# A change to a kernel

A Trainium2 kernel in Tile. Each change is traced through the code before it is run; then its result is given, and at the end why.

## The inputs

From the reference program:

~~~python
D_MODEL = 2048
BATCH = 1
SEQ = 256
DEPTH = 1
ALPHA = (2.0 * DEPTH) ** 0.25
BETA = (8.0 * DEPTH) ** -0.25
LN_EPS = 1e-5
RMS_EPS = 1e-5
SSD_D_INNER = 2 * D_MODEL
SSD_HEAD_DIM = 64
SSD_N_HEADS = SSD_D_INNER // SSD_HEAD_DIM
SSD_N_GROUPS = 8
SSD_HEADS_PER_GROUP = SSD_N_HEADS // SSD_N_GROUPS
SSD_D_STATE = 128
SSD_CONV_W = 4
SSD_CONV_DIM = SSD_D_INNER + 2 * SSD_N_GROUPS * SSD_D_STATE
SSD_CHUNK = 128
GLA_N_HEADS = 4
GLA_D_KEY = D_MODEL // 2
GLA_D_VALUE = D_MODEL
GLA_HEAD_K = GLA_D_KEY // GLA_N_HEADS
GLA_HEAD_V = GLA_D_VALUE // GLA_N_HEADS
GLA_GATE_RANK = 16
GLA_GATE_NORMALIZER = 16.0
GLA_CHUNK = 64
D_FF = 4 * D_MODEL
IN_SPLIT_SIZES = (SSD_D_INNER, SSD_CONV_DIM, SSD_N_HEADS, GLA_D_KEY, GLA_D_KEY, GLA_D_VALUE, GLA_D_VALUE, GLA_GATE_RANK, D_MODEL, D_MODEL)
D_IN_PROJ = SSD_D_INNER + SSD_CONV_DIM + SSD_N_HEADS + 2 * GLA_D_KEY + 2 * GLA_D_VALUE + GLA_GATE_RANK + 2 * D_MODEL
kernel_name = 'hybrid_ssd_gla_deepnorm'
~~~

The reference program's inputs, by name, type and shape:

~~~text
x: float32 [1, 256, 2048]
w_in: float32 [1, 2048, 20560]
ssd_conv_w: float32 [1, 4, 6144]
ssd_conv_b: float32 [1, 6144]
ssd_dt_bias: float32 [1, 64]
ssd_A_log: float32 [1, 64]
ssd_D: float32 [1, 64]
ssd_norm_w: float32 [1, 4096]
gla_gk_w: float32 [1, 16, 1024]
gla_gk_b: float32 [1, 1024]
gla_norm_w: float32 [1, 512]
w_ssd_branch: float32 [1, 4096, 2048]
w_gla_branch: float32 [1, 2048, 2048]
gate_bias: float32 [1, 2, 2048]
w_out: float32 [1, 2048, 2048]
ln1_g: float32 [1, 2048]
ln1_b: float32 [1, 2048]
w_up: float32 [1, 2048, 8192]
w_down: float32 [1, 8192, 2048]
ln2_g: float32 [1, 2048]
ln2_b: float32 [1, 2048]
~~~

## The kernel

This version passes the check below.

~~~python
from collections import deque
from contextlib import ExitStack
import numpy as np
import concourse.bass as bass
import concourse.tile as tile
from concourse import mybir
from concourse.masks import make_identity
from concourse._compat import with_exitstack
F32 = mybir.dt.float32
F32R = mybir.dt.float32r
AF = mybir.ActivationFunctionType
ALU = mybir.AluOpType
PSUM = bass.MemoryType.PSUM
DRAM = bass.MemoryType.DRAM
P = 128
T = 256
D = 2048
KT = D // P
ALPHA = 2.0 ** 0.25
EPS = 1e-5
NG = 8
NH = 4
NF_G = 6
NF_S = 7
C_Z, C_XS, C_B, C_C, C_DT = 0, 4096, 8192, 9216, 10240
C_Q, C_K, C_V, C_G, C_LR = 10304, 11328, 12352, 14400, 16448
C_GS, C_GG = 16464, 18512
K_CW, K_CB, K_SN, K_GN, K_GKB, K_GB, K_L1G, K_L1B, K_DTB, K_AL, K_END = (
    0, 192, 240, 272, 276, 284, 316, 332, 348, 349, 350)
def weight_plan():
    plan = []
    for h in range(NH):
        if h == 0:
            for i in range(4):
                plan += [("A", "w_in", 512 * i, c) for c in (C_V, C_G)]
                if i == 1:
                    plan.append(("S", "w_in", 0, 0))
        else:
            for c in (C_V, C_G):
                plan += [("A", "w_in", 512 * i, c + h * 512) for i in range(4)]
        for c in (C_Q, C_K):
            plan += [("B", "w_in", 0, c + h * 256 + i * P) for i in range(2)]
    plan += [("B", "w_in", 0, C_GG + f * P) for f in range(NF_G)]
    for f in range(KT):
        plan.append(("B", "w_gla_branch", 0, f * P))
        if f + NF_G < KT:
            plan.append(("B", "w_in", 0, C_GG + (f + NF_G) * P))
    for g in range(NG):
        plan += [("B", "w_in", 0, C_XS + g * 512 + i * P) for i in range(4)]
        plan += [("B", "w_in", 0, C_B + g * P), ("B", "w_in", 0, C_C + g * P)]
        plan += [("A", "w_in", 512 * i, C_Z + g * 512) for i in range(4)]
    plan += [("B", "w_in", 0, C_GS + f * P) for f in range(NF_S)]
    for f in range(KT):
        plan += [("B", "w_ssd_branch", r, f * P) for r in (0, 2048)]
        if f + NF_S < KT:
            plan.append(("B", "w_in", 0, C_GS + (f + NF_S) * P))
    for n in range(4):
        plan += [("R" if n == 3 else "A", "w_out", 512 * i, n * 512) for i in range(4)]
    def up(g):
        head = [("R", "w_up", 512 * i, 0) for i in range(4)] if g == 0 else []
        return head + [("B", "w_up", 0, g * 2048 + f * P) for f in range(len(head), 16)]
    def down(g):
        return [("R" if g == 3 and n == 3 else "A", "w_down", g * 2048 + 512 * i, n * 512)
                for n in range(4) for i in range(4)]
    plan += up(0) + up(1) + down(0) + up(2) + down(1) + up(3) + down(2) + down(3)
    return plan
class Stream:
    def __init__(self, tc, ctx, ws, plan):
        self.nc = tc.nc
        self.ws = ws
        self.plan = plan
        self.raw_pool = ctx.enter_context(tc.tile_pool(name="wraw", bufs=3))
        self.spl_pool = ctx.enter_context(tc.tile_pool(name="wspl", bufs=3))
        self.raws = deque()
        self.resident = None
        self.before = {}
        self.n_raw = 0
        self.halves = deque()
        self.n_half = 0
        self.pos = 0
    def _load(self):
        if self.n_raw < len(self.plan):
            if self.n_raw in self.before:
                self.before[self.n_raw]()
            t = self.raw_pool.tile([P, 2048], F32, name="wr", tag="wr")
            self.nc.sync.dma_start(t, self.ws[self.n_raw])
            self.raws.append(t)
            self.n_raw += 1
    def start(self, between):
        t = self.raw_pool.tile([P, 2048], F32, name="wr", tag="wr")
        for i in range(4):
            q = slice(i * 512, (i + 1) * 512)
            self.nc.sync.dma_start(t[:, q], self.ws[0, :, q])
            between(i)
        self.raws.append(t)
        self.n_raw = 1
        self._load()
        self._load()
    def split_first(self, i):
        if i % 2 == 0:
            hi = self.spl_pool.tile([P, 1024], F32R, name="whi", tag="whi")
            lo = self.spl_pool.tile([P, 1024], F32R, name="wlo", tag="wlo")
            self.halves.append((hi, lo))
            self.n_half += 1
        hi, lo = self.halves[-1]
        q = slice(i % 2 * 512, i % 2 * 512 + 512)
        raw = self.raws[0][:, i * 512:(i + 1) * 512]
        self._two(hi[:, q], lo[:, q], raw)
        if i == 3:
            self.raws.popleft()
    def _two(self, hi, lo, raw):
        self.nc.scalar.copy(hi, raw)
        self.nc.vector.tensor_tensor(lo, raw, hi.bitcast(F32), ALU.subtract)
    def _split(self):
        u, s = divmod(self.n_half, 2)
        while self.n_raw <= u + 2 and self.n_raw < len(self.plan):
            self._load()
        raw = self.raws[0][:, s * 1024:(s + 1) * 1024]
        if self.plan[u][0] == "R":
            hi, lo = self.resident(self.plan[u][1], self.plan[u][2] // 256 % 8 + s)
        else:
            hi = self.spl_pool.tile([P, 1024], F32R, name="whi", tag="whi")
            lo = self.spl_pool.tile([P, 1024], F32R, name="wlo", tag="wlo")
        self._two(hi, lo, raw)
        self.halves.append((hi, lo))
        self.n_half += 1
        if s == 1:
            self.raws.popleft()
    def ahead(self, n):
        while len(self.halves) < n and self.n_half < 2 * len(self.plan):
            self._split()
    def half(self):
        self.ahead(3)
        return self.halves.popleft()
    def expect(self, form, mat, row, col):
        assert self.plan[self.pos] == (form, mat, row, col), (self.plan[self.pos], form, mat, row, col)
        self.pos += 1
@with_exitstack
def hybrid_layer(ctx, tc, ws, xT, x, cst, gkw, dpar, lnp, out):
    nc = tc.nc
    V, S, G, PE = nc.vector, nc.scalar, nc.gpsimd, nc.tensor
    cp = ctx.enter_context(tc.tile_pool(name="const", bufs=1))
    big = ctx.enter_context(tc.tile_pool(name="big", bufs=1))
    psm = ctx.enter_context(tc.tile_pool(name="psm", bufs=4, space=PSUM))
    pss = ctx.enter_context(tc.tile_pool(name="pss", bufs=4, space=PSUM))
    bsum = ctx.enter_context(tc.tile_pool(name="bsum", bufs=3))
    dr = ctx.enter_context(tc.tile_pool(name="dr", bufs=1, space=DRAM))
    st = Stream(tc, ctx, ws, weight_plan())
    def mtile():
        return psm.tile([P, 512], F32, name="mm", tag="mm")
    def stile():
        return pss.tile([P, 512], F32, name="sd", tag="sd")
    warm = cp.tile([P, P], F32, name="warm")
    V.memset(warm, 1.0)
    warm_act = cp.tile([P, 1], F32, name="warm_act")
    S.copy(warm_act, warm[:, 0:1])
    ps0 = stile()
    for _ in range(10):
        PE.matmul(ps0[:, 0:P], warm, warm, start=True, stop=True)
    ident = cp.tile([P, P], F32, name="ident")
    make_identity(nc, ident)
    tril = cp.tile([P, P], F32, name="tril")
    G.memset(tril, 1.0)
    G.affine_select(out=tril, in_=tril, pattern=[[1, P]], compare_op=ALU.is_ge,
                    fill=0.0, base=0, channel_multiplier=-1)
    nhalf = cp.tile([P, 1], F32, name="nhalf")
    G.memset(nhalf, -0.5)
    one = cp.tile([P, 1], F32, name="one")
    G.memset(one, 1.0)
    mask64 = cp.tile([P, 4, 64], F32, name="mask64")
    G.memset(mask64, 1.0)
    G.memset(mask64[:, :, 0:1], 0.0)
    mask128 = cp.tile([64, 2, 128], F32, name="mask128")
    G.memset(mask128, 1.0)
    G.memset(mask128[:, :, 0:1], 0.0)
    def kcol(i, rows=P):
        return K[0:rows, i:i + 1]
    side = deque()
    def run_side(n):
        while n > 0 and side:
            try:
                if next(side[0]) == "blocked":
                    return
                n -= 1
            except StopIteration:
                side.popleft()
    def drain(gen=None):
        while side and (gen is None or gen in side):
            run_side(1)
    STEPS = 2
    def mm_b(form, mat, col, acts, steps=STEPS, bank=None):
        ps = (bank or mtile)()
        n = len(acts)
        for r, act in enumerate(acts):
            st.expect(form, mat, r * 2048, col)
            for s in range(2):
                hi, lo = st.half()
                hi = hi.rearrange("p (k c) -> p k c", k=8)
                lo = lo.rearrange("p (k c) -> p k c", k=8)
                for k in range(8):
                    kt = s * 8 + k
                    a = act(kt)
                    first = r == 0 and kt == 0
                    last = r == n - 1 and kt == 15
                    PE.matmul(ps, hi[:, k], a.rearrange("p s t -> p (s t)"), start=first, stop=False)
                    PE.matmul(ps[:, T:], lo[:, k], a[:, 0], start=False, stop=last)
                run_side(steps)
        y = bsum.tile([P, T], F32, name="bsum", tag="bsum")
        S.copy(y, ps[:, T:])
        V.tensor_tensor(y, ps[:, 0:T], y, ALU.add)
        return y
    def a_unit(ps, mat, row, col, u, act, steps=STEPS):
        st.expect("A", mat, row + u * 512, col)
        for s in range(2):
            hi, lo = st.half()
            hi = hi.rearrange("p (k c) -> p k c", k=2)
            lo = lo.rearrange("p (k c) -> p k c", k=2)
            for k in range(2):
                kt = u * 4 + s * 2 + k
                a = act(kt)
                ah, al = a[:, 0], a[:, 1]
                for t in range(2):
                    tt = slice(t * P, (t + 1) * P)
                    PE.matmul(ps[t], ah[:, tt], hi[:, k], start=kt == 0, stop=False)
                    PE.matmul(ps[t], ah[:, tt], lo[:, k], start=False, stop=False)
                    PE.matmul(ps[t], al[:, tt], hi[:, k], start=False, stop=kt == 15)
            run_side(steps)
    def mm_a(mat, row, col, act, steps=STEPS):
        ps = [mtile(), mtile()]
        for u in range(4):
            a_unit(ps, mat, row, col, u, act, steps)
        return ps
    def mm_r(mat, row, col, act, after, steps=STEPS):
        kept = []
        for t in range(2):
            ps = mtile()
            tt = slice(t * P, (t + 1) * P)
            for i in range(8):
                if t == 0:
                    if i % 2 == 0:
                        st.expect("R", mat, row + i * 256, col)
                    kept.append(st.half())
                hi, lo = (a.rearrange("p (k c) -> p k c", k=2) for a in kept[i])
                for k in range(2):
                    kt = 2 * i + k
                    a = act(kt)
                    ah, al = a[:, 0], a[:, 1]
                    PE.matmul(ps, ah[:, tt], hi[:, k], start=kt == 0, stop=False)
                    PE.matmul(ps, ah[:, tt], lo[:, k], start=False, stop=False)
                    PE.matmul(ps, al[:, tt], hi[:, k], start=False, stop=kt == 15)
                if t == 1:
                    st.ahead(min(i, 4))
                run_side(steps)
            after(t, ps)
    def rstd_of(pool, ss, scale):
        v = pool.tile([P, 1], F32, name="rv", tag="rv", bufs=2)
        r = pool.tile([P, 1], F32, name="rr", tag="rr", bufs=2)
        V.tensor_scalar(v, ss, scale, EPS, ALU.mult, ALU.add)
        G.tensor_tensor(r, v, nhalf, ALU.pow)
        return r
    xs = big.tile([P, KT, 2, T], F32R, name="act", tag="act")
    def xact(kt):
        return xs[:, kt]
    K = cp.tile([P, K_END], F32, name="K")
    Dbc = cp.tile([P, 64], F32, name="Dbc")
    ysplit = ctx.enter_context(tc.tile_pool(name="ysplit", bufs=8))
    def ypair():
        return ysplit.tile([P, 4, 2, T], F32R, name="ys", tag="ys")
    def resident(mat, i):
        if mat == "w_down" and i >= 4:
            if i == 4:
                last.append(big.tile([P, KT, 2, T], F32R, name="act", tag="act"))
            a = last[0][:, 4 * (i - 4):4 * (i - 3)]
        else:
            a = ypair()
        a = a.rearrange("p k s t -> p (k s t)")
        return a[:, 0:1024], a[:, 1024:2048]
    last = []
    st.resident = resident
    def yact(tiles):
        def f(kt):
            return tiles[kt // 4][:, kt % 4]
        return f
    acs_dram = dr.tile([64, T], F32, name="acs_dram")
    mg_dram = [dr.tile([P, T], F32, name=f"mg_dram{f}") for f in range(KT)]
    tokp = cp.tile([P, 6, 64], F32, name="tokp")
    def side_dt(dtT, pool):
        y = dtT
        e = pool.tile([64, T], F32, name="dt_e")
        r = pool.tile([64, T], F32, name="dt_r")
        s2 = pool.tile([64, T], F32, name="dt_s2")
        p = pool.tile([64, T], F32, name="dt_p")
        nA = pool.tile([64, 1], F32, name="dt_nA")
        S.activation(e, y, AF.Abs)
        S.activation(e, e, AF.Exp, scale=-1.0)
        S.activation(nA, kcol(K_AL, 64), AF.Exp)
        V.tensor_scalar(r, e, 2.0, None, ALU.add)
        yield
        V.reciprocal(r, r)
        yield
        V.tensor_tensor(r, r, e, ALU.mult)
        yield
        V.tensor_tensor(s2, r, r, ALU.mult)
        V.tensor_scalar(p, s2, 1.0 / 17.0, None, ALU.mult)
        yield
        for k in range(7, 0, -1):
            V.scalar_tensor_tensor(p, p, 1.0 / (2 * k + 1), s2, ALU.add, ALU.mult)
            yield
        V.scalar_tensor_tensor(p, p, 1.0, r, ALU.add, ALU.mult)
        yield
        V.tensor_scalar(y, y, 0.0, None, ALU.max)
        yield
        V.scalar_tensor_tensor(y, p, 2.0, y, ALU.mult, ALU.add)
        yield
        V.tensor_scalar(p, y, nA, -1.0, ALU.mult, ALU.mult)
        yield
        V.tensor_tensor_scan(e, mask128.rearrange("p c i -> p (c i)"), p, 0.0, ALU.mult, ALU.add)
        nc.scalar.dma_start(acs_dram, e)
        yield
        S.activation(s2[:, 0:P], e[:, 0:P], AF.Exp, scale=-1.0, bias=e[:, P - 1:P])
        S.activation(s2[:, P:T], e[:, P:T], AF.Exp)
        V.tensor_tensor(s2[:, 0:P], s2[:, 0:P], y[:, 0:P], ALU.mult)
        yield
        ps = stile()
        for i, src in enumerate((y[:, 0:P], y[:, P:T], e[:, 0:P], e[:, P:T], s2[:, 0:P], s2[:, P:T])):
            PE.transpose(ps[:, i * 64:(i + 1) * 64], src, ident[0:64, 0:64])
        S.copy(tokp, ps[:, 0:384].rearrange("p (a b) -> p a b", a=6))
        yield
    with tc.tile_pool(name="gla", bufs=1) as gp:
        ga_scope = ExitStack()
        ga = ga_scope.enter_context(tc.tile_pool(name="gla_in", bufs=1, side="right"))
        gkw_sb = ga.tile([16, 1024], F32, name="gkw_sb")
        lrT = ga.tile([16, T], F32, name="lrT")
        dtT = ga.tile([64, T], F32, name="dtT")
        Gs = gp.tile([P, 8, T], F32, name="Gs")
        att = gp.tile([P, 3, P], F32, name="att")
        xp_scope = ExitStack()
        xp = xp_scope.enter_context(tc.tile_pool(name="xin", bufs=1, side="right"))
        xr = {}
        def load_x(*parts):
            for i in parts:
                xr[i] = xp.tile([P, 2, T], F32, name="xr", tag="xr", bufs=4)
                nc.sync.dma_start(xr[i], xT[:, 2 * i:2 * i + 2])
        def split_x(i):
            d = xs[:, 2 * i:2 * i + 2]
            S.copy(d[:, :, 0], xr[i])
            V.tensor_tensor(d[:, :, 1], xr[i], d[:, :, 0].bitcast(F32), ALU.subtract)
        def side_x():
            for i in range(2, 8):
                split_x(i)
                if i < 6:
                    load_x(i + 2)
                yield
        load_x(0)
        st.before[2] = lambda: load_x(2, 3)
        st.start(lambda i: load_x(1) if i == 1 else None)
        split_x(0)
        st.split_first(0)
        st.split_first(1)
        split_x(1)
        st.split_first(2)
        st.split_first(3)
        nc.scalar.dma_start(K, cst)
        nc.scalar.dma_start(Dbc, dpar.broadcast_to([P, 64]))
        nc.scalar.dma_start(gkw_sb, gkw)
        side.append(side_x())
        decayed = []
        def side_gk(dec):
            yb = ga.tile([P, 8, T], F32, name="yb")
            for f2 in range(4):
                ps = stile()
                for j in range(2):
                    f = f2 * 2 + j
                    PE.matmul(ps[:, j * T:(j + 1) * T], gkw_sb[:, f * P:(f + 1) * P], lrT, start=True, stop=True)
                    S.activation(yb[:, f], ps[:, j * T:(j + 1) * T], AF.Identity, bias=kcol(K_GKB + f))
                yield
            for f in range(0, 8, 2):
                S.activation(Gs[:, f:f + 2], yb[:, f:f + 2], AF.Abs)
                S.activation(Gs[:, f:f + 2], Gs[:, f:f + 2], AF.Exp, scale=-1.0)
                yield
            for f in range(0, 8, 2):
                S.activation(Gs[:, f:f + 2], Gs[:, f:f + 2], AF.Ln, bias=one)
                yield
            for f in range(0, 8, 2):
                V.scalar_tensor_tensor(yb[:, f:f + 2], yb[:, f:f + 2], 0.0, Gs[:, f:f + 2], ALU.min, ALU.subtract)
                for j in range(f, f + 2):
                    V.tensor_tensor_scan(Gs[:, j], mask64.rearrange("p c i -> p (c i)"), yb[:, j],
                                         0.0, ALU.mult, ALU.add)
                    yield
                if f == 0:
                    yield from side_decay(0, *dec)
                    decayed.append(1)
        def side_gla(qg, kg, kd, vt, sg, eG, ot):
            for t in range(2):
                tt = slice(t * P, (t + 1) * P)
                ps = stile()
                for kt in range(2):
                    PE.matmul(ps[:, 0:P], kg[:, kt, tt], qg[:, kt, tt], start=kt == 0, stop=kt == 1)
                for kt in range(2):
                    PE.matmul(ps[0:64, P:P + 64], kd[:, kt, t * P:t * P + 64], qg[:, kt, t * P + 64:(t + 1) * P],
                              start=kt == 0, stop=kt == 1)
                S.copy(att[:, t], ps[:, 0:P])
                S.copy(att[0:64, t, 64:P], ps[0:64, P:P + 64])
                G.affine_select(out=att[:, t], in_=att[:, t], pattern=[[1, P]],
                                compare_op=ALU.is_ge, fill=0.0, base=0, channel_multiplier=-1)
                yield
            for kt in range(2):
                V.tensor_scalar(kd[:, kt, 0:64], kd[:, kt, 0:64], eG[:, kt, 127:128], None, ALU.mult)
                V.tensor_scalar(qg[:, kt, 192:256], qg[:, kt, 192:256], eG[:, kt, 191:192], None, ALU.mult)
            yield
            ps = stile()
            for kt in range(2):
                PE.matmul(ps[:, 0:P], kd[:, kt, 0:P], qg[:, kt, P:T], start=kt == 0, stop=kt == 1)
            S.copy(att[:, 2], ps[:, 0:P])
            yield
            for t in range(2):
                po = stile()
                PE.matmul(po, att[:, t], vt[:, t], start=True, stop=t == 0)
                if t == 1:
                    PE.matmul(po, att[:, 2], vt[:, 0], start=False, stop=True)
                yield
                ss = gp.tile([P, 1], F32, name="gss", bufs=2)
                S.activation(kd.rearrange("p a b -> p (a b)"), po, AF.Square, accum_out=ss)
                r = rstd_of(gp, ss, 1.0 / 512.0)
                V.scalar_tensor_tensor(sg[:, t], po, r, sg[:, t], ALU.mult, ALU.mult)
                yield
            for v2 in range(2):
                ps = stile()
                for j in range(2):
                    for t in range(2):
                        c = j * T + t * P
                        f = (v2 * 2 + j) * P
                        PE.transpose(ps[:, c:c + P], sg[:, t, f:f + P], ident)
                yield
                for j in range(2):
                    f = v2 * 2 + j
                    pj = ps[:, j * T:(j + 1) * T]
                    S.activation(ot[:, f, 0], pj, AF.Copy, scale=kcol(K_GN + f))
                    V.scalar_tensor_tensor(ot[:, f, 1], pj, kcol(K_GN + f), ot[:, f, 0].bitcast(F32),
                                           ALU.mult, ALU.subtract)
                    yield
        def decay_tiles():
            return [gp.tile([P, 2, T], F32, name=n, tag=n) for n in ("eG", "kg", "kd", "qg")]
        def side_decay(h, eG, kg, kd, qg):
            Gh = Gs[:, 2 * h:2 * h + 2]
            S.activation(eG, Gh, AF.Exp, scale=1.0 / 16.0)
            yield
            S.activation(kg, Gh, AF.Exp, scale=-1.0 / 16.0)
            yield
            Gc = Gh.rearrange("p f (c i) -> p (f c) i", c=4)
            V.tensor_tensor(kd.rearrange("p f (c i) -> p (f c) i", c=4),
                            Gc[:, :, 63:64].broadcast_to([P, 8, 64]), Gc, ALU.subtract)
            S.activation(kd, kd, AF.Exp, scale=1.0 / 16.0)
            yield
        otiles = []
        for h in range(NH):
            if h == 0:
                psv, psg = [mtile(), mtile()], [mtile(), mtile()]
                for u in range(4):
                    a_unit(psv, "w_in", 0, C_V, u, xact)
                    a_unit(psg, "w_in", 0, C_G, u, xact)
                    if u == 1:
                        ps = mm_b("S", "w_in", 0, [xact], bank=stile)
                        S.activation(dtT, ps[0:64], AF.Identity, bias=kcol(K_DTB, 64))
                        S.copy(lrT, ps[64:80])
                        drain()
                        xp_scope.close()
                        dec = decay_tiles()
                        side.append(side_gk(dec))
                        side.append(side_dt(dtT, ga))
            else:
                psv = mm_a("w_in", 0, C_V + h * 512, xact)
            if h > 0:
                drain()
            if h == 1:
                ga_scope.close()
            vt = gp.tile([P, 2, 512], F32, name="vt")
            for t in range(2):
                S.copy(vt[:, t], psv[t])
            if h > 0:
                dec = decay_tiles()
                side.append(side_decay(h, *dec))
            eG, kg, kd, qg = dec
            sg = gp.tile([P, 2, 512], F32, name="sg")
            if h > 0:
                psg = mm_a("w_in", 0, C_G + h * 512, xact)
            for t in range(2):
                S.activation(sg[:, t], psg[t], AF.Silu)
            if h > 0:
                drain()
            while not decayed:
                run_side(1)
            for i in range(2):
                ps = mm_b("B", "w_in", C_Q + h * 256 + i * P, [xact])
                V.scalar_tensor_tensor(qg[:, i], ps, 1.0 / 16.0, eG[:, i], ALU.mult, ALU.mult)
            for i in range(2):
                ps = mm_b("B", "w_in", C_K + h * 256 + i * P, [xact])
                V.tensor_tensor(kg[:, i], ps, kg[:, i], ALU.mult)
                V.tensor_tensor(kd[:, i], ps, kd[:, i], ALU.mult)
            ot = ypair()
            otiles.append(ot)
            side.append(side_gla(qg, kg, kd, vt, sg, eG, ot))
        with tc.tile_pool(name="gb", bufs=1, side="right") as bp:
            sgr = [None] * KT
            def gate(f, c0, kb):
                sgr[f] = bp.tile([P, T], F32, name="sgr", tag="sgr", bufs=NF_G + 1)
                ps = mm_b("B", "w_in", c0 + f * P, [xact])
                S.activation(sgr[f], ps, AF.Sigmoid, bias=kcol(kb + f))
            for f in range(NF_G):
                gate(f, C_GG, K_GB + 16)
            drain()
            for f in range(KT):
                ps = mm_b("B", "w_gla_branch", f * P, [yact(otiles)])
                m = bp.tile([P, T], F32, name="mgt", tag="mgt", bufs=2)
                V.tensor_tensor(m, ps, sgr[f], ALU.mult)
                nc.scalar.dma_start(mg_dram[f], m)
                if f + NF_G < KT:
                    gate(f + NF_G, C_GG, K_GB + 16)
    ssd_scope = ExitStack()
    sp = ssd_scope.enter_context(tc.tile_pool(name="ssd", bufs=1))
    def side_ssd(g, u, sz, yt, ready):
        abc = sp.tile([P, 8, T], F32, name="abc")
        nc.scalar.dma_start(
            abc.rearrange("p h t -> p (h t)"),
            acs_dram[g * 8:(g + 1) * 8].rearrange("(o h) t -> o (h t)", o=1).broadcast_to([P, 8 * T]))
        S.activation(u[:, 3:6], u[:, 3:6], AF.Silu)
        S.activation(u[:, 0:3], u[:, 0:3], AF.Silu)
        yield
        BT, CT = u[:, 4], u[:, 5]
        ps = stile()
        for c in range(2):
            cc = slice(c * P, (c + 1) * P)
            PE.matmul(ps[:, cc], BT[:, cc], CT[:, cc], start=True, stop=True)
        PE.transpose(ps[:, 2 * P:3 * P], BT[:, 0:P], ident)
        cbm = sp.tile([P, 2, P], F32, name="cbm")
        Bt = sp.tile([P, P], F32, name="Bt")
        V.tensor_tensor(cbm, ps[:, 0:2 * P].rearrange("p (c i) -> p c i", c=2),
                        tril[:, None, :].broadcast_to([P, 2, P]), ALU.mult)
        S.copy(Bt, ps[:, 2 * P:3 * P])
        yield
        hs = slice(g * 8, (g + 1) * 8)
        def hb(ap):
            return ap[:, hs, None].broadcast_to([P, 8, 64])
        ys = []
        prev = sp.tile([P, 512], F32, name="prev")
        for c in range(2):
            cc = slice(c * P, (c + 1) * P)
            ps = stile()
            for f in range(4):
                PE.transpose(ps[:, f * P:(f + 1) * P], u[:, f, cc], ident)
            psh = ps.rearrange("p (h e) -> p h e", h=8)
            yield
            xdt = sp.tile([P, 8, 64], F32, name="xdt")
            yD = sp.tile([P, 8, 64], F32, name="yD", bufs=2)
            V.tensor_tensor(xdt, psh, hb(tokp[:, c]), ALU.mult)
            if c == 0:
                xw = sp.tile([P, 8, 64], F32, name="xw", tag="xw")
                V.tensor_tensor(xw, psh, hb(tokp[:, 4]), ALU.mult)
            yield
            V.tensor_tensor(yD, psh, hb(Dbc), ALU.mult)
            yield
            M = sp.tile([P, 8, P], F32, name="M", bufs=2)
            for h in range(8):
                V.tensor_scalar(M[:, h], abc[:, h, cc], tokp[:, 2 + c, g * 8 + h:g * 8 + h + 1], 0.0,
                                ALU.subtract, ALU.min)
                if h == 3:
                    S.activation(M[:, 0:4], M[:, 0:4], AF.Exp)
                    yield
            S.activation(M[:, 4:8], M[:, 4:8], AF.Exp)
            yield
            for q in range(2):
                V.tensor_tensor(M[:, 4 * q:4 * q + 4], M[:, 4 * q:4 * q + 4],
                                cbm[:, c:c + 1].broadcast_to([P, 4, P]), ALU.mult)
                yield
            if c == 0:
                ps = stile()
                PE.matmul(ps, Bt, xw.rearrange("p h e -> p (h e)"), start=True, stop=True)
                S.copy(prev, ps)
                yield
            else:
                ps = stile()
                PE.matmul(ps, CT[:, cc], prev, start=True, stop=True)
                yo = sp.tile([P, 8, 64], F32, name="yo", tag="xw")
                V.tensor_tensor(yo, ps.rearrange("p (h e) -> p h e", h=8), hb(tokp[:, 5]), ALU.mult)
                V.tensor_tensor(yD, yD, yo, ALU.add)
                yield
            py = stile()
            for h in range(8):
                PE.matmul(py[:, h * 64:(h + 1) * 64], M[:, h], xdt[:, h], start=True, stop=True)
            yield
            yf = yD.rearrange("p h e -> p (h e)")
            V.tensor_tensor(yf, yf, py, ALU.add)
            ys.append(yf)
            yield
        while not ready:
            yield "blocked"
        for c in range(2):
            y = ys[c]
            V.tensor_tensor(y, y, sz[:, c], ALU.mult)
            ss = sp.tile([P, 1], F32, name="sss", bufs=2)
            S.activation(sz[:, c], y, AF.Square, accum_out=ss)
            r = rstd_of(sp, ss, 1.0 / 512.0)
            S.activation(y, y, AF.Copy, scale=r)
            yield
        for v2 in range(2):
            ps = stile()
            for j in range(2):
                for c in range(2):
                    f = (v2 * 2 + j) * P
                    o = j * T + c * P
                    PE.transpose(ps[:, o:o + P], ys[c][:, f:f + P], ident)
            yield
            for j in range(2):
                f = v2 * 2 + j
                w = kcol(K_SN + g * 4 + f)
                pj = ps[:, j * T:(j + 1) * T]
                S.activation(yt[:, f, 0], pj, AF.Copy, scale=w)
                V.scalar_tensor_tensor(yt[:, f, 1], pj, w, yt[:, f, 0].bitcast(F32), ALU.mult, ALU.subtract)
                yield
    ytiles = []
    for g in range(NG):
        u = sp.tile([P, 6, T], F32, name="u", bufs=2)
        for i in range(6):
            col = C_XS + g * 512 + i * P if i < 4 else (C_B if i == 4 else C_C) + g * P
            ft = g * 4 + i if i < 4 else 32 + (i - 4) * 8 + g
            ps = mm_b("B", "w_in", col, [xact])
            S.activation(u[:, i], ps, AF.Identity, scale=kcol(K_CW + ft * 4 + 3), bias=kcol(K_CB + ft))
            for j in range(1, 4):
                V.scalar_tensor_tensor(u[:, i, j:T], ps[:, 0:T - j], kcol(K_CW + ft * 4 + 3 - j),
                                       u[:, i, j:T], ALU.mult, ALU.add)
        yt = ypair()
        ytiles.append(yt)
        drain()
        sz = sp.tile([P, 2, 512], F32, name="sz")
        ready = []
        side.append(side_ssd(g, u, sz, yt, ready))
        ps = mm_a("w_in", 0, C_Z + g * 512, xact)
        for t in range(2):
            S.activation(sz[:, t], ps[t], AF.Silu)
        ready.append(1)
    with tc.tile_pool(name="sgate", bufs=1, side="right") as bp:
        sgr = [None] * KT
        mgl = [None] * KT
        def gate(f, c0, kb):
            sgr[f] = bp.tile([P, T], F32, name="sgr", tag="sgr", bufs=NF_S + 1)
            ps = mm_b("B", "w_in", c0 + f * P, [xact])
            S.activation(sgr[f], ps, AF.Sigmoid, bias=kcol(kb + f))
        for f in range(NF_S):
            gate(f, C_GS, K_GB)
        drain()
        ssd_scope.close()
        merged_scope = ExitStack()
        mp = merged_scope.enter_context(tc.tile_pool(name="merged", bufs=1))
        ms = mp.tile([P, KT, 2, T], F32R, name="ms")
        def mgload(f):
            if f < KT:
                mgl[f] = bp.tile([P, T], F32, name="mgl", tag="mgl", bufs=2)
                nc.scalar.dma_start(mgl[f], mg_dram[f])
        mgload(0)
        for f in range(KT):
            mgload(f + 1)
            ps = mm_b("B", "w_ssd_branch", f * P, [yact(ytiles[0:4]), yact(ytiles[4:8])])
            V.tensor_tensor(sgr[f], ps, sgr[f], ALU.mult)
            V.tensor_tensor(sgr[f], sgr[f], mgl[f], ALU.add)
            S.copy(ms[:, f, 0], sgr[f])
            V.tensor_tensor(ms[:, f, 1], sgr[f], ms[:, f, 0].bitcast(F32), ALU.subtract)
            if f + NF_S < KT:
                gate(f + NF_S, C_GS, K_GB)
    lp = ctx.enter_context(tc.tile_pool(name="ln", bufs=1, side="right"))
    acc = lp.tile([P, 2, D], F32, name="acc")
    for t in range(2):
        nc.scalar.dma_start(acc[:, t], x[t * P:(t + 1) * P])
    def mact(kt):
        return ms[:, kt]
    def aggregate(stats):
        mv = lp.tile([P, 2], F32, name="mv", tag="mv", bufs=2)
        V.bn_aggr(mv, stats)
        r = rstd_of(lp, mv[:, 1:2], 1.0)
        nm = lp.tile([P, 1], F32, name="nm", tag="nm", bufs=2)
        V.scalar_tensor_tensor(nm, mv[:, 0:1], -1.0, r, ALU.mult, ALU.mult)
        return mv, r, nm
    stats = lp.tile([P, 2, 4, 6], F32, name="stats")
    def wout_out(t, n, ps):
        nn = slice(n * 512, (n + 1) * 512)
        V.scalar_tensor_tensor(acc[:, t, nn], acc[:, t, nn], ALPHA, ps, ALU.mult, ALU.add)
        V.bn_stats(stats[:, t, n], acc[:, t, nn])
    for n in range(3):
        ps = mm_a("w_out", 0, n * 512, mact)
        for t in range(2):
            wout_out(t, n, ps[t])
    hs = big.tile([P, KT, 2, T], F32R, name="act", tag="act")
    def side_ln1(t):
        mv, r, nm = aggregate(stats[:, t])
        yield
        for n in range(4):
            nn = slice(n * 512, (n + 1) * 512)
            S.activation(acc[:, t, nn], acc[:, t, nn], AF.Identity, scale=r, bias=nm)
            ps = stile()
            for j in range(4):
                f = n * 4 + j
                PE.transpose(ps[:, j * P:(j + 1) * P], acc[:, t, f * P:(f + 1) * P], ident)
            yield
            hf = lp.tile([P, 512], F32, name="hf", tag="hf", bufs=2).rearrange("p (a b) -> p a b", a=4)
            for j in range(4):
                f = n * 4 + j
                pj = ps[:, j * P:(j + 1) * P]
                if j % 2 == 0:
                    V.tensor_scalar(hf[:, j], pj, kcol(K_L1G + f), kcol(K_L1B + f), ALU.mult, ALU.add)
                else:
                    S.activation(hf[:, j], pj, AF.Identity, scale=kcol(K_L1G + f), bias=kcol(K_L1B + f))
            yield
            d = hs[:, n * 4:n * 4 + 4, :, t * P:(t + 1) * P]
            S.copy(d[:, :, 0], hf)
            V.tensor_tensor(d[:, :, 1], hf, d[:, :, 0].bitcast(F32), ALU.subtract)
            yield
    def wout_last(t, ps):
        wout_out(t, 3, ps)
        side.append(side_ln1(t))
    mm_r("w_out", 0, 3 * 512, mact, wout_last, steps=1)
    drain()
    def hact(kt):
        return hs[:, kt]
    utiles = {g: [] for g in range(4)}
    r0 = []
    def up_first(t, ps):
        if t == 0:
            drain()
            merged_scope.close()
        r0.append(lp.tile([P, 512], F32, name="hf", tag="hf", bufs=2))
        S.activation(r0[t], ps, AF.Relu)
        V.tensor_tensor(r0[t], r0[t], r0[t], ALU.mult)
        if t == 0:
            return
        utiles[0].append(ypair())
        a = utiles[0][0]
        for j in range(4):
            ps = stile()
            for tt in range(2):
                PE.transpose(ps[:, tt * P:(tt + 1) * P], r0[tt][:, j * P:(j + 1) * P], ident)
            S.copy(a[:, j, 0], ps[:, :T])
            V.tensor_tensor(a[:, j, 1], ps[:, :T], a[:, j, 0].bitcast(F32), ALU.subtract)
    mm_r("w_up", 0, 0, hact, up_first, steps=2)
    lq = ctx.enter_context(tc.tile_pool(name="lq", bufs=1))
    def side_resid():
        for n in range(4):
            nn = slice(n * 512, (n + 1) * 512)
            gb = lq.tile([P, 2, 512], F32, name="gb", tag="gb", bufs=2)
            for j in range(2):
                nc.scalar.dma_start(gb[:, j], lnp[j:j + 1, nn].broadcast_to([P, 512]))
            yield
            for t in range(2):
                V.scalar_tensor_tensor(acc[:, t, nn], acc[:, t, nn], ALPHA, gb[:, 0], ALU.mult, ALU.mult)
                yield
                V.scalar_tensor_tensor(acc[:, t, nn], gb[:, 1], ALPHA, acc[:, t, nn], ALU.mult, ALU.add)
                yield
    side.append(side_resid())
    def up(g):
        for f in range(4 if g == 0 else 0, 16):
            if f % 4 == 0:
                utiles[g].append(ypair())
            ps = mm_b("B", "w_up", g * 2048 + f * P, [hact], steps=1)
            uu = lq.tile([P, T], F32, name="uu", tag="uu", bufs=2)
            V.scalar_tensor_tensor(uu, ps, 0.0, ps, ALU.max, ALU.mult)
            a = utiles[g][f // 4][:, f % 4]
            S.copy(a[:, 0], uu)
            V.tensor_tensor(a[:, 1], uu, a[:, 0].bitcast(F32), ALU.subtract)
    stats2 = lp.tile([P, 2, 4, 6], F32, name="stats2")
    def down_out(g, n, t, ps):
        nn = slice(n * 512, (n + 1) * 512)
        V.tensor_tensor(acc[:, t, nn], acc[:, t, nn], ps, ALU.add)
        if g == 3:
            V.bn_stats(stats2[:, t, n], acc[:, t, nn])
    def down(g):
        for n in range(3 if g == 3 else 4):
            ps = mm_a("w_down", g * 2048, n * 512, yact(utiles[g]), steps=1)
            for t in range(2):
                down_out(g, n, t, ps[t])
    def out_dma(t, n):
        nn = slice(n * 512, (n + 1) * 512)
        nc.sync.dma_start(out[t * P:(t + 1) * P, nn], acc[:, t, nn])
    def side_ln2_first():
        mv, r, nm = aggregate(stats2[:, 0])
        yield
        for n in range(4):
            a = acc[:, 0, n * 512:(n + 1) * 512]
            S.activation(a, a, AF.Identity, scale=r, bias=nm)
            yield
            V.tensor_tensor(a, a, gb2[:, 0, n * 512:(n + 1) * 512], ALU.mult)
            yield
            V.tensor_tensor(a, a, gb2[:, 1, n * 512:(n + 1) * 512], ALU.add)
            out_dma(0, n)
            yield
        for n in range(3):
            a = acc[:, 1, n * 512:(n + 1) * 512]
            V.tensor_tensor(a, a, gb2[:, 0, n * 512:(n + 1) * 512], ALU.mult)
            yield
    def ln2_last():
        mv, r, nm = aggregate(stats2[:, 1])
        sh = [lq.tile([P, 512], F32, name=f"sh{n}") for n in range(3)]
        def blk(n):
            return (acc[:, 1, n * 512:(n + 1) * 512], gb2[:, 0, n * 512:(n + 1) * 512],
                    gb2[:, 1, n * 512:(n + 1) * 512])
        a0, g0, b0 = blk(0)
        a1, g1, b1 = blk(1)
        a2, g2, b2 = blk(2)
        a3, g3, b3 = blk(3)
        S.activation(sh[1], g1, AF.Copy, scale=nm)
        S.activation(a3, a3, AF.Identity, scale=r, bias=nm)
        S.activation(a2, a2, AF.Copy, scale=r)
        G.tensor_tensor(sh[1], sh[1], b1, ALU.add)
        G.tensor_tensor(a3, a3, g3, ALU.mult)
        V.scalar_tensor_tensor(sh[0], g0, nm, b0, ALU.mult, ALU.add)
        V.scalar_tensor_tensor(a0, a0, r, sh[0], ALU.mult, ALU.add)
        out_dma(1, 0)
        V.scalar_tensor_tensor(sh[2], g2, nm, b2, ALU.mult, ALU.add)
        V.tensor_tensor(a2, a2, sh[2], ALU.add)
        out_dma(1, 2)
        V.scalar_tensor_tensor(a1, a1, r, sh[1], ALU.mult, ALU.add)
        out_dma(1, 1)
        V.tensor_tensor(a3, a3, b3, ALU.add)
        out_dma(1, 3)
    up(0)
    up(1)
    drain()
    down(0)
    up(2)
    down(1)
    up(3)
    down(2)
    gb2 = lq.tile([P, 2, D], F32, name="gb2")
    for j in range(2):
        nc.scalar.dma_start(gb2[:, j], lnp[2 + j:3 + j].broadcast_to([P, D]))
    down(3)
    def down_last(t, ps):
        down_out(3, 3, t, ps)
        if t == 0:
            side.append(side_ln2_first())
        else:
            drain()
            ln2_last()
    mm_r("w_down", 3 * 2048, 3 * 512, yact(utiles[3]), down_last, steps=2)
    drain()
def pack(inputs):
    f = {k: np.asarray(v) for k, v in inputs.items()}
    x = f["x"][0]
    mats = {k: f[k][0] for k in ("w_in", "w_ssd_branch", "w_gla_branch", "w_out", "w_up", "w_down")}
    plan = weight_plan()
    ws = np.zeros((len(plan), P, 2048), np.float32)
    for i, (form, mat, row, col) in enumerate(plan):
        w = mats[mat]
        if form == "S":
            b = np.zeros((2048, P), np.float32)
            b[:, 0:64] = w[:, C_DT:C_DT + 64]
            b[:, 64:80] = w[:, C_LR:C_LR + 16]
            ws[i] = b.reshape(16, P, P).transpose(1, 0, 2).reshape(P, 2048)
        elif form == "B":
            b = w[row:row + 2048, col:col + P]
            ws[i] = b.reshape(16, P, P).transpose(1, 0, 2).reshape(P, 2048)
        else:
            b = w[row:row + 512, col:col + 512]
            ws[i] = b.reshape(4, P, 512).transpose(1, 0, 2).reshape(P, 2048)
    xT = np.ascontiguousarray(x.T.reshape(KT, P, T).transpose(1, 0, 2))
    cst = np.zeros((P, K_END), np.float32)
    cst[:, K_CW:K_CB] = f["ssd_conv_w"][0].reshape(4, 48, P).transpose(2, 1, 0).reshape(P, 192)
    cst[:, K_CB:K_SN] = f["ssd_conv_b"][0].reshape(48, P).T
    cst[:, K_SN:K_GN] = f["ssd_norm_w"][0].reshape(32, P).T
    cst[:, K_GN:K_GKB] = f["gla_norm_w"][0].reshape(4, P).T
    cst[:, K_GKB:K_GB] = f["gla_gk_b"][0].reshape(8, P).T
    cst[:, K_GB:K_L1G] = f["gate_bias"][0].reshape(32, P).T
    cst[:, K_L1G:K_L1B] = f["ln1_g"][0].reshape(16, P).T
    cst[:, K_L1B:K_DTB] = f["ln1_b"][0].reshape(16, P).T
    cst[0:64, K_DTB] = f["ssd_dt_bias"][0]
    cst[0:64, K_AL] = f["ssd_A_log"][0]
    lnp = np.stack([f[k][0] for k in ("ln1_g", "ln1_b", "ln2_g", "ln2_b")])
    return {"ws": ws, "xT": xT, "x": x, "cst": cst, "gkw": f["gla_gk_w"][0],
            "dpar": f["ssd_D"][0][None, :], "lnp": lnp}
def kernel(**inputs):
    import concourse.bacc as _bacc
    from concourse.bass_utils import run_bass_kernel_spmd as _run
    nc = _bacc.Bacc("TRN2", target_bir_lowering=False, num_devices=1)
    arrays, args = {}, []
    for name, a in pack(inputs).items():
        a = np.ascontiguousarray(a)
        arrays[f"in_{name}_dram"] = a
        args.append(nc.dram_tensor(f"in_{name}_dram", a.shape, mybir.dt.from_np(a.dtype), kind="ExternalInput").ap())
    args.append(nc.dram_tensor("out_0_dram", (T, D), F32, kind="ExternalOutput").ap())
    with tile.TileContext(nc) as tc:
        hybrid_layer(tc, *args)
    r = _run(nc, [arrays], core_ids=[0])
    return r.results[0]["out_0_dram"].reshape(1, T, D)
~~~

## The check

Each version is built for the chip and then run in the instruction-level simulator with its race detector on. The run must end, and the outputs must be finite and agree with the reference within bounds. A version can fail by a data race, a semaphore race, a deadlock, NaN or inf, wrong values, a read of memory that it has not written, or a refusal by the build. The simulator fills memory that was never written with NaN and refuses most reads of bytes that still belong to an earlier tile. Tile gives a tile its slot at its first write; tiles of one tag take their slots in the order in which the code first writes them, while other ready work may be reordered; a deadlock over slots is found when the kernel is built.

## Change 1, to the kernel above

~~~diff
--- before.py
+++ after.py
@@ -188,7 +188,10 @@
         while side and (gen is None or gen in side):
             run_side(1)
     STEPS = 2
-    def mm_b(form, mat, col, acts, steps=STEPS, bank=None):
+    def mm_b(form, mat, col, acts, steps=STEPS, bank=None, lead=1, spare=0):
+        if spare:
+            dead = stile()
+            PE.matmul(dead[:, 0:spare], ident, acts[0](0).rearrange("p s t -> p (s t)").bitcast(F32)[:, 0:spare], start=True, stop=True)
         ps = (bank or mtile)()
         n = len(acts)
         for r, act in enumerate(acts):
@@ -197,13 +200,15 @@
                 hi, lo = st.half()
                 hi = hi.rearrange("p (k c) -> p k c", k=8)
                 lo = lo.rearrange("p (k c) -> p k c", k=8)
-                for k in range(8):
-                    kt = s * 8 + k
-                    a = act(kt)
-                    first = r == 0 and kt == 0
-                    last = r == n - 1 and kt == 15
-                    PE.matmul(ps, hi[:, k], a.rearrange("p s t -> p (s t)"), start=first, stop=False)
-                    PE.matmul(ps[:, T:], lo[:, k], a[:, 0], start=False, stop=last)
+                w = lead if s == 0 and r == 0 else 1
+                for k in range(0, 8, w):
+                    for i in range(k, k + w):
+                        kt = s * 8 + i
+                        PE.matmul(ps, hi[:, i], act(kt).rearrange("p s t -> p (s t)"),
+                                  start=r == 0 and kt == 0, stop=False)
+                    for i in range(k, k + w):
+                        kt = s * 8 + i
+                        PE.matmul(ps[:, T:], lo[:, i], act(kt)[:, 0], start=False, stop=r == n - 1 and kt == 15)
                 run_side(steps)
         y = bsum.tile([P, T], F32, name="bsum", tag="bsum")
         S.copy(y, ps[:, T:])
@@ -491,7 +496,8 @@
             while not decayed:
                 run_side(1)
             for i in range(2):
-                ps = mm_b("B", "w_in", C_Q + h * 256 + i * P, [xact])
+                ps = mm_b("B", "w_in", C_Q + h * 256 + i * P, [xact],
+                          lead=(2, 4, 8, 1)[h] if i == 0 else 1, spare=512 if h == 3 and i == 0 else 0)
                 V.scalar_tensor_tensor(qg[:, i], ps, 1.0 / 16.0, eG[:, i], ALU.mult, ALU.mult)
             for i in range(2):
                 ps = mm_b("B", "w_in", C_K + h * 256 + i * P, [xact])
@@ -504,7 +510,7 @@
             sgr = [None] * KT
             def gate(f, c0, kb):
                 sgr[f] = bp.tile([P, T], F32, name="sgr", tag="sgr", bufs=NF_G + 1)
-                ps = mm_b("B", "w_in", c0 + f * P, [xact])
+                ps = mm_b("B", "w_in", c0 + f * P, [xact], lead=8 if f == 0 else 1)
                 S.activation(sgr[f], ps, AF.Sigmoid, bias=kcol(kb + f))
             for f in range(NF_G):
                 gate(f, C_GG, K_GB + 16)
@@ -643,7 +649,7 @@
         mgl = [None] * KT
         def gate(f, c0, kb):
             sgr[f] = bp.tile([P, T], F32, name="sgr", tag="sgr", bufs=NF_S + 1)
-            ps = mm_b("B", "w_in", c0 + f * P, [xact])
+            ps = mm_b("B", "w_in", c0 + f * P, [xact], spare=256 if f == NF_S - 1 else 0)
             S.activation(sgr[f], ps, AF.Sigmoid, bias=kcol(kb + f))
         for f in range(NF_S):
             gate(f, C_GS, K_GB)
@@ -758,7 +764,8 @@
         for f in range(4 if g == 0 else 0, 16):
             if f % 4 == 0:
                 utiles[g].append(ypair())
-            ps = mm_b("B", "w_up", g * 2048 + f * P, [hact], steps=1)
+            ps = mm_b("B", "w_up", g * 2048 + f * P, [hact], steps=1,
+                      lead=2 if g == 2 and f == 0 else 1, spare=512 if g == 3 and f == 0 else 0)
             uu = lq.tile([P, T], F32, name="uu", tag="uu", bufs=2)
             V.scalar_tensor_tensor(uu, ps, 0.0, ps, ALU.max, ALU.mult)
             a = utiles[g][f // 4][:, f % 4]
~~~

### Trace

1. The diff, in order.
   - `mm_b` signature: adds `lead` and `spare`. If `spare` is set, one fp32 matmul with `ident` goes into a new `sd` tile (pool `pss`, one bank, 4 slots).
   - `mm_b` inner loop: the first half of the first activation is cut into groups of `w`. Each group issues all its hi matmuls, then all its lo matmuls, into `ps`.
   - GLA query call: `lead` 2, 4, 8, 1 for h = 0..3 at `i == 0`; `spare=512` at h = 3.
   - GLA `gate`: `lead=8` at f = 0.
   - SSD `gate`: `spare=256` at f = 6.
   - `up`: `lead=2` at g = 2, f = 0; `spare=512` at g = 3, f = 0.

2. Does the regrouped loop cover every k exactly once? `w` is 1, 2, 4 or 8, and all divide 8.
   - With w = 2 and k = 0: hi 0, hi 1, lo 0, lo 1. The middle trip k = 4 gives 4, 5, 4, 5. The last, k = 6, gives hi 6, hi 7, lo 6, lo 7.
   - With w = 8 there is one trip: hi 0..7, then lo 0..7.
   - With w = 1 each inner loop has one pass, which is the former order.
   - For s = 1 or r = 1, w is 1, and for s = 1 `kt = s * 8 + i` runs 8..15.

   Coverage is complete.

3. Are the accumulation flags still right? `start=r == 0 and kt == 0` is true only for the first hi matmul, which writes all 512 columns. The Trainium skill's PSUM page says `first_mm` clears the bits of the bank and overwrites, and later matmuls without it add where the bit is set. Hi 0 sets the bits for all 512 columns, so hi 1 adds, and lo 0 adds into columns 256..511 whether it comes second or ninth. No lo matmul comes ahead of hi 0. The stop sits on lo at kt = 15 of the last r, where w is 1, so it is the last write of the group. The sum holds the same products with only the fp32 order changed, a rounding-level difference. The flags hold.

4. Do the names in the loop clash? `i` is now local to `mm_b`; callers' `i` is in another scope. `last` was local in `mm_b` and no longer exists there; the outer `last = []` is used only in `resident`, and nothing left in `mm_b` refers to it. `first` has no remaining use. `act(kt)[:, 0]` is the hi part [128, 256], as `a[:, 0]` was. Nothing breaks.

5. Could holding lo reads back upset the weight stream? `st.half()` is called once per half as before, and both `hi` and `lo` are fully read before the next `half()`. The `whi` and `wlo` tags have 3 slots. The split for half j + 3 needs the reads of half j, which stand earlier in the TensorE order. The `expect` calls and the `run_side(steps)` count are untouched. No wait turns round on itself.

6. Is the spare matmul legal?
   - `ident` is a [128, 128] F32 SBUF tile, the stationary operand.
   - The moving operand is `acts[0](0)`, [128, 2, 256] F32R, rearranged to [128, 512], bitcast to F32 of equal size and sliced to 512 or 256 columns. Both operands are F32.
   - `po` already takes a 512-column fp32 matmul from `vt[:, t]`, whose operands have the same dtype and widths.
   - The output `dead[:, 0:spare]` is at most 512 fp32, 2 KiB, one bank, in line with the limit of one bank per matmul output.

   The operation does not use F32R, so no rounding condition on its producers arises. Legal.

7. Who wrote what it reads? `ident` comes from `make_identity` near the top.
   - At h = 3, `xs[:, 0]` was written by `split_x(0)`: `S.copy` for index 0 and `V.tensor_tensor` for index 1, so all 512 columns hold data.
   - At SSD gate f = 6 `xs` is still live: later gates f = 7..15 read it, and `hs` takes the single `act` slot only after them.
   - At g = 3, `hact` gives `hs[:, 0]`. `side_ln1` with n = 0 writes both parts of it for t = 0 and t = 1, and `drain()` follows before `w_up`.
   - The tile taken by `resident` for `w_down` at i = 4 is allocated in the splits for the last block of down(3), after up(3). Its release of `hs` waits for the spare read too, and that read is already in the TensorE queue.

   All bytes are written and owned.

8. Can `dead` deadlock over `sd` slots? It has one writer and no reader, so its release depends only on its own matmul; `ps0` in the warm-up is likewise written only.
   - At h = 3, the `drain()` after `sg` leaves `side` empty before the query call. No suspended generator holds an `sd` tile.
   - At g = 3, `side_resid` was drained before down(0) and uses no `sd` tile. `side` is empty.
   - At SSD gate f = 6, take as the worst case that `side_ssd` for g = 7 were still suspended. Across a yield it holds one live tile: `ps` through `psh`, or `py`, or the transposes at the end. With four slots, `dead` takes another. The slot it takes belongs to an earlier tile whose readers are all traced already. The generator's next `stile()` follows its reads of the held tile.

   No cycle forms, in any of the three places.

9. Is there a bank conflict or a cleared bit? `dead` has its own bank, so its `start=True` clears only bits there. The PSUM page warns that VectorE or ScalarE reads of a bank collide with a TensorE write; the previous tenant's readers must finish before the slot passes on, and Tile carries that wait. The next tenant begins with `start=True` or a transpose, which overwrite; on that page a matmul write leaves bits set, but `first_mm` clears them. `ps` in `mm_b` comes from another pool unless `bank=stile`, and that call has no spare. Ordered.

10. Does an unread result reach anything? No instruction reads `dead`, so no value, NaN or mismatch can come from it. SBUF allocation does not grow, and PSUM stays at 4 + 4 banks.

11. Weighing. No fault was found. The riskiest new access is the spare matmul at SSD gate f = 6, in case `side_ssd` still held an `sd` tile there; the four slots of `pss` and the single tile held across any yield close it. The regrouping is closed by `start=r == 0 and kt == 0` on the first hi matmul. The forecast is that the version passes.

Verdict before the run: it passes the check (chance of passing: 96 in 100).

### Result

The version passed the check. It also gave the right result on a Trainium2 chip.

## Why change 1 passed

A near version deadlocked:

~~~text
DeadlockException: Deadlock detected!
Tile act_11293 (needed by I-11426, InstTensorCopy from kernel.py::719) is waiting for a slot of tag 'act' (without tag= or offset=, a tile's tag is its name) of pool 'big' (bufs=1); all of that tag's slots are held by act_111.
Tile hf_11476 (needed by I-11477, InstTensorScalarPtr from kernel.py::714) is waiting for a slot of tag 'hf' (without tag= or offset=, a tile's tag is its name) of pool 'ln' (bufs=2); all of that tag's slots are held by hf_11410, hf_11449.
[cut]
~~~

From that version to this one:

~~~diff
--- before.py
+++ after.py
@@ -192,5 +192,5 @@
         if spare:
             dead = stile()
-            PE.matmul(dead[:, 0:spare], ident, xs[:, 0].rearrange("p s t -> p (s t)").bitcast(F32)[:, 0:spare], start=True, stop=True)
+            PE.matmul(dead[:, 0:spare], ident, acts[0](0).rearrange("p s t -> p (s t)").bitcast(F32)[:, 0:spare], start=True, stop=True)
         ps = (bank or mtile)()
         n = len(acts)
~~~

The spare matmul for `g == 3 and f == 0` could most easily have broken the kernel. It comes after `hs` has taken over from `xs`, and both are tiles of tag `act` in pool `big` with `bufs=1`. This version reads `acts[0](0)`. There that means `hact(0)`, which is `hs[:, 0]`, so the last reads of `xs` remain in the later SSD gates, before `hs` is first written.

The near version read `xs[:, 0]` at that call. `xs` could then be released only after the spare matmul in `up(3)`. That matmul needs an `sd` slot behind the `sd` tiles of `side_ln1` and `up_first`. Those of `up_first` need products of `hs`, which itself waits for the slot of `xs`.

The message shows this. `act_11293`, first written by an InstTensorCopy (likely `S.copy(d[:, :, 0], hf)`), waits while `act_111`, likely `xs`, holds the only slot. The `hf` entry follows from it: two `hf` tiles cannot be released until their values reach `hs`, so a third gets no slot.

The message shows the new tile waiting for a slot that the old one holds; that a slot is freed only after the old tile's last access is inferred from it. The other spare calls pass `xact`, so both versions read the same bytes there. The regrouping keeps `start` on the first hi matmul.

The trace in hindsight. The forecast was right. Step 7 decided it: "At g = 3, `hact` gives `hs[:, 0]`", together with its note that `hs` takes the single `act` slot only after the later gates. It also checked the next tenant, the tile that `resident` takes, against the new read.



Step 11 ranked the spare at SSD gate f = 6 as riskiest. The near version's run points instead to the operand at g = 3, which step 7 had already closed. The pass and the chip result settle the doubts over the regrouped sums, the F32 bitcast operand and the `sd` slots.

To carry over. When an added read sits in a helper called from many phases, resolve its operand at each call and check that no later tile of the same `bufs=1` tag has been first written before it. A late read of the earlier tile holds the slot and closes a cycle if it waits on work that needs the new tile.
